# A change to a kernel

A Trainium2 kernel in raw Bass. Each change is traced through the code before it is run; then its result is given, and at the end why.

## The inputs

From the reference program:

~~~python
D_MODEL = 2048
BATCH = 1
SEQ = 512
DEPTH = 1
D_MIX = D_MODEL
W_POOL = D_MIX // 4
W_CONV = D_MIX // 4
W_DSA = D_MIX // 4
W_NSA = D_MIX - W_POOL - W_CONV - W_DSA
HEAD_DIM = 128
POOL_WINDOWS = (2, 4, 8, 16)
N_POOL_GROUPS = len(POOL_WINDOWS)
POOL_GROUP = W_POOL // N_POOL_GROUPS
CONV_WIDTH = 31
DSA_HEADS = W_DSA // HEAD_DIM
IDX_HEADS = 8
IDX_DIM = 64
DSA_TOPK_MAX = 256
NSA_HEADS = W_NSA // HEAD_DIM
NSA_CMP_BLOCK = 32
NSA_CMP_STRIDE = 16
NSA_SEL_BLOCK = 64
NSA_SEL_TOPK = 16
NSA_WINDOW = 512
Q_BLOCK = 128
D_FF = ((8 * D_MODEL + 3 * 256 - 1) // (3 * 256)) * 256
DN_ALPHA = (2 * DEPTH) ** 0.25
DN_BETA = (8 * DEPTH) ** -0.25
ATTN_SCALE = HEAD_DIM ** -0.5
IDX_SCALE = (IDX_HEADS * IDX_DIM) ** -0.5
IN_SIZES = (
    W_POOL,
    W_CONV, W_CONV,
    W_DSA, HEAD_DIM, HEAD_DIM,
    IDX_HEADS * IDX_DIM, IDX_DIM, IDX_HEADS,
    W_NSA,
    HEAD_DIM, HEAD_DIM,
    HEAD_DIM, HEAD_DIM,
    HEAD_DIM, HEAD_DIM,
    NSA_HEADS * 3,
)
def setup_inputs(seed: int = 0) -> dict:
    key = jax.random.key(seed)
    ks = jax.random.split(key, 24)
    L = DEPTH
    def nrm(k, shape, scale):
        return jax.random.normal(k, shape, jnp.float32) * scale
    return {
        'x': nrm(ks[0], (BATCH, SEQ, D_MODEL), 1.0),
        'w_in': nrm(ks[1], (L, D_MODEL, D_IN), D_MODEL ** -0.5),
        'w_out': nrm(ks[2], (L, D_MIX, D_MODEL), D_MIX ** -0.5 * DN_BETA),
        'pool_w': nrm(ks[3], (L, N_POOL_GROUPS, POOL_GROUP, POOL_GROUP), POOL_GROUP ** -0.5),
        'pool_scale': 1.0 + nrm(ks[4], (L, W_POOL), 0.1),
        'conv_w': nrm(ks[5], (L, CONV_WIDTH, W_CONV), CONV_WIDTH ** -0.5),
        'conv_b': nrm(ks[6], (L, W_CONV), 0.02),
        'conv_ln_g': 1.0 + nrm(ks[7], (L, W_CONV), 0.05),
        'conv_ln_b': nrm(ks[8], (L, W_CONV), 0.02),
        'conv_pw_w': nrm(ks[9], (L, W_CONV, W_CONV), W_CONV ** -0.5),
        'conv_pw_b': nrm(ks[10], (L, W_CONV), 0.02),
        'cmp_pos_k': nrm(ks[11], (L, NSA_CMP_BLOCK, HEAD_DIM), 0.1),
        'cmp_pos_v': nrm(ks[12], (L, NSA_CMP_BLOCK, HEAD_DIM), 0.1),
        'cmp_k_w1': nrm(ks[13], (L, NSA_CMP_BLOCK * HEAD_DIM, HEAD_DIM), (NSA_CMP_BLOCK * HEAD_DIM) ** -0.5),
        'cmp_k_w2': nrm(ks[14], (L, HEAD_DIM, HEAD_DIM), HEAD_DIM ** -0.5),
        'cmp_v_w1': nrm(ks[15], (L, NSA_CMP_BLOCK * HEAD_DIM, HEAD_DIM), (NSA_CMP_BLOCK * HEAD_DIM) ** -0.5),
        'cmp_v_w2': nrm(ks[16], (L, HEAD_DIM, HEAD_DIM), HEAD_DIM ** -0.5),
        'ln1_g': 1.0 + nrm(ks[17], (L, D_MODEL), 0.05),
        'ln1_b': nrm(ks[18], (L, D_MODEL), 0.02),
        'ln2_g': 1.0 + nrm(ks[19], (L, D_MODEL), 0.05),
        'ln2_b': nrm(ks[20], (L, D_MODEL), 0.02),
        'w_gate_up': nrm(ks[21], (L, D_MODEL, 2 * D_FF), D_MODEL ** -0.5),
        'w_down': nrm(ks[22], (L, D_FF, D_MODEL), D_FF ** -0.5 * DN_BETA),
    }
def setup_inputs(seed=0):
    import zlib
    import numpy as np
    out = dict(_drawn_inputs(seed))
    spreads = {}
    factors = {'conv_b': 8.0,
     'conv_ln_g': 6.256,
     'conv_ln_b': 24.303,
     'conv_pw_b': 8.0,
     'cmp_pos_k': 8.0,
     'cmp_pos_v': 7.445,
     'cmp_k_w1': 4.116,
     'cmp_k_w2': 4.119,
     'ln1_b': 2.731,
     'ln2_b': 2.875,
     'pool_scale': 3.813}
    for name, (base, spread) in spreads.items():
        noise = np.random.default_rng([zlib.crc32(name.encode()), seed]).standard_normal(out[name].shape)
        drawn = base * np.exp(spread * noise) if base else spread * noise
        out[name] = jnp.asarray(drawn.astype(out[name].dtype))
    for name, factor in factors.items():
        out[name] = (out[name] * factor).astype(out[name].dtype)
    return out
~~~

## The kernel

This version passes the check below. Parts that the changes do not touch are left out, as marked.

~~~python
from contextlib import ExitStack
import numpy as np
import concourse.bass as bass
from concourse import mybir
F32 = mybir.dt.float32
F32R = mybir.dt.float32r
ALU = mybir.AluOpType
ACT = mybir.ActivationFunctionType
AX = mybir.AxisListType
P = 128
SEQ = 512
D_MODEL = 2048
KT = D_MODEL // P
TT = SEQ // P
D_FF = 5632
HEADS = 4
IDX_HEADS, IDX_DIM = 8, 64
TOPK = min(256, SEQ // 4)
CONV_WIDTH = 31
CMP_BLOCK, CMP_STRIDE = 32, 16
N_CMP = (SEQ - CMP_BLOCK) // CMP_STRIDE + 1
ALPHA = 2.0 ** 0.25
LN_EPS = 1e-5
ATTN_SCALE = float(P) ** -0.5
IDX_SCALE = float(IDX_HEADS * IDX_DIM) ** -0.5
SLOPES_DSA = [2.0 ** -(2 * h + 1) for h in range(HEADS)]
SLOPES_NSA = [2.0 ** -(2 * h + 2) for h in range(HEADS)]
MASKED = -1e30
PICKED = -3e38
SLAB = 2048
C_POOL, C_A, C_G, C_DQ, C_IQ, C_IK, C_NQ, C_NG = 0, 512, 1024, 1536, 2304, 2816, 2888, 4168
W_IKW, W_NG = IDX_DIM + IDX_HEADS, 3 * HEADS
N_IDX, N_IKWG, N_CONV, N_POOL, N_QKV = 0, 4, 5, 13, 17
N_IN = 33
N_OUT = 16
FF_CHUNKS = D_FF // P
FF_GROUPS = FF_CHUNKS // 4
S_IQ, S_IKWG, S_CONV, S_SPARE, S_POOL, S_DQ, S_DK, S_DV, S_NQ = 0, 4, 5, 9, 10, 14, 18, 19, 20
S_CK, S_CV, S_SK, S_SV, S_WK, S_WV = 24, 25, 26, 27, 28, 29
N_SLOTS = 30
CONV_OUT = [S_SPARE, S_CONV, S_CONV + 1, S_CONV + 2]
VEC_ROWS = CONV_WIDTH + 5
V_CB, V_LG, V_LB, V_PB, V_PS = range(CONV_WIDTH, VEC_ROWS)
UNITS = [(S_DQ + h, S_DK, S_DV, SLOPES_DSA[h]) for h in range(HEADS)]
for _h in range(HEADS):
    UNITS += [(S_NQ + _h, S_SK, S_SV, SLOPES_NSA[_h]), (S_NQ + _h, S_WK, S_WV, SLOPES_NSA[_h])]
N_UNITS = len(UNITS)
N_TILES = N_UNITS * TT
SLAB_OF = {S_POOL + g: N_POOL + g for g in range(4)}
SLAB_OF.update({S_DQ + s: N_QKV + s for s in range(16)})
T_SLOTS = [S_IQ, S_IQ + 1, S_IQ + 2, S_IQ + 3, S_IKWG, S_CONV + 3]
RING = len(T_SLOTS)
TURN_LAG = RING - 1
WEIGH_LAG = TURN_LAG + 2
OUT_LAG = WEIGH_LAG + 1
LO_LAG = OUT_LAG + 1
PW_BANKS = [2, 3, 6, 7]
X1_BANKS = [0, 1, 2, 3, 6, 7]
SEL_OFF = [None, 0, 2 * P, 5 * P]
MIX_ORDER = list(range(4, 8)) + list(range(0, 4)) + list(range(8, 16))
def head_of(u):
    return u if u < HEADS else HEADS + (u - HEADS) // 2
def closes_head(u):
    return u < HEADS or (u - HEADS) % 2 == 1
def build(nc, x, w_in, w_out, pool_w, pool_scale, conv_w, conv_b, conv_ln_g, conv_ln_b, conv_pw_w,
          conv_pw_b, cmp_pos_k, cmp_pos_v, cmp_k_w1, cmp_k_w2, cmp_v_w1, cmp_v_w2, ln1_g, ln1_b,
          ln2_g, ln2_b, w_gate_up, w_down, out):
    with ExitStack() as ctx:
        def sb(name, shape, dt=F32, where=ctx):
            return where.enter_context(nc.sbuf_tensor(name, shape, dt))
        def sem(name):
            return ctx.enter_context(nc.semaphore(name))
        psum = ctx.enter_context(nc.psum_tensor("psum", [P, 8, SEQ], F32))
        act_hi = sb("act_hi", [P, KT, SEQ], F32R)
        act_lo = sb("act_lo", [P, KT, SEQ], F32R)
        w_hi = sb("w_hi", [P, 2, SLAB], F32R)
        w_lo = sb("w_lo", [P, 2, SLAB], F32R)
        raw = sb("raw", [P, 2, SLAB])
        stats = sb("stats", [P, TT, 4, 6])
        moments = sb("moments", [P, TT, 2])
        rstd = sb("rstd", [P, TT])
# ... lines 82 to 87 left out
            def sbm(name, shape):
                return sb(name, shape, F32, mixing)
# ... lines 90 to 113 left out
        acc = sb("acc", [P, TT, D_MODEL], F32, feed)
        ln_g = sb("ln_g", [P, D_MODEL], F32, feed)
        ln_b = sb("ln_b", [P, D_MODEL], F32, feed)
        h_hi = sb("h_hi", [P, 4, SEQ], F32R, feed)
        h_lo = sb("h_lo", [P, 4, SEQ], F32R, feed)
# ... lines 119 to 128 left out
        rstd_conv = proj[:, S_CONV + 3, :]
        tmp_a, tmp_b = blk[:, 0, 0:SEQ], blk[:, 0, SEQ:2 * SEQ]
        cmp_pT = blk[0:N_CMP, :, :].rearrange("c a b -> c (a b)").rearrange("c (h s) -> c h s", h=HEADS)
        late_hi = [act_hi[:, 4 * c:4 * c + 4, :].rearrange("p k n -> p (k n)") for c in range(2)]
        late_lo = [act_lo[:, 4 * c:4 * c + 4, :].rearrange("p k n -> p (k n)") for c in range(2)]
        raw_loaded = [sem(f"raw_loaded{i}") for i in range(2)]
        aux_used = sem("aux_used")
        split_begun = sem("split_begun")
        hi_done = sem("hi_done")
        split_done = sem("split_done")
        slab_done = sem("slab_done")
# ... lines 140 to 197 left out
        tile_done = sem("tile_done")
        tile_added = sem("tile_added")
        var_ready = sem("var_ready")
        std_done = sem("std_done")
        rstd_ready = sem("rstd_ready")
        xn_ready = sem("xn_ready")
        gained = sem("gained")
        x1_ready = [sem(f"x1_ready{i}") for i in range(TT)]
# ... lines 206 to 213 left out
        y_ready = [sem(f"y_ready{i}") for i in range(TT)]
# ... lines 215 to 221 left out
        N_AUX = 6
        FF0 = N_IN + N_OUT
        TILES0 = 8
        def copied(eng, n):
            eng.wait_ge(bank_free[n % 2], n // 2 + 1)
        def tile_ready(eng, group, slab, i):
            if i < TT - 1:
                eng.wait_ge(tile_done, group * (TT - 1) + (i + 1))
            else:
                eng.wait_ge(slab_done, slab + 1)
        def aux_slot(a):
            return (N_IN + a) % 2
        block = ctx.enter_context(nc.Block())
        @block.sync
        def _(sp):
            def load(slot, src, shape_k):
                dst = raw[:, slot, 0:shape_k * (SLAB // shape_k)].rearrange("p (k n) -> p k n", k=shape_k)
                nc.sync.dma_start(dst, src).then_inc(raw_loaded[slot], 16)
            def x_tile(i):
                nc.sync.dma_start(x_nat[:, i, :], x_dram[:, i, :]).then_inc(x_loaded[i], 16)
# ... lines 242 to 267 left out
            def pairs(count, first, column):
                with sp.Fori(0, count) as c:
                    sp.wait_ge(split_done, 2 * c + (first - 1))
                    load(1, win[:, :, bass.ds(c * (2 * P) + column, P)], KT)
                    sp.wait_ge(split_done, 2 * c + first)
                    load(0, win[:, :, bass.ds(c * (2 * P) + (column + P), P)], KT)
# ... lines 274 to 300 left out
            with sp.Fori(1, 4) as n:
                for kq in range(4):
                    sp.wait_ge(split_done, 4 * n + (N_IN + kq - 1))
                    load((kq + 1) % 2, wout[:, 4 * kq:4 * kq + 4, bass.ds(n * SEQ, SEQ)], 4)
            def gate_up(first, chunk):
                for u in range(2):
                    sp.wait_ge(split_done, first + (u - 1))
                    load((u + 1) % 2, wgu[:, :, bass.ds(chunk * P + u * D_FF, P)], KT)
            def down(first, group):
                for n in range(4):
                    sp.wait_ge(split_done, first + (n - 1))
                    load((n + 1) % 2, wdown[:, bass.ds(group * 4, 4), n * SEQ:(n + 1) * SEQ], 4)
            gate_up(FF0, 0)
            gate_up(FF0 + 2, 1)
            for i in range(TT):
                sp.wait_ge(x1_ready[i], 1)
            nc.sync.dma_start(ln_g[:, :], ln2_g.to_broadcast([P, D_MODEL])).then_inc(ln_loaded, 16)
            nc.sync.dma_start(ln_b[:, :], ln2_b.to_broadcast([P, D_MODEL])).then_inc(ln_loaded, 16)
            with sp.Fori(0, FF_GROUPS - 1) as g:
                gate_up(g * 12 + (FF0 + 4), g * 4 + 2)
# ... lines 321 to 331 left out
            for h in range(2):
                sp.wait_ge(y_ready[TT - 1], h + 1)
                cols = slice(h * D_MODEL // 2, (h + 1) * D_MODEL // 2)
                nc.sync.dma_start(out_dram[:, TT - 1, cols], acc[:, TT - 1, cols]).then_inc(stored, 16)
            sp.wait_ge(stored, 16 * (TT + 1))
        @block.gpsimd
        def _(pool):
            nc.gpsimd.memset(ident[:, :], 0.0).then_inc(const_ready, 1)
            pool.wait_ge(const_ready, 1)
            nc.gpsimd.affine_select(out=ident[:, :], in_=ident[:, :], compare_op=ALU.not_equal, fill=1.0,
                                    base=0, pattern=[[-1, P]], channel_multiplier=1).then_inc(ident_ready, 1)
            def split(slot, loads, n, words=SLAB):
                pool.wait_ge(raw_loaded[slot], loads)
                if not (isinstance(n, int) and n < 2):
                    pool.wait_ge(slab_done, n - 1)
                nc.gpsimd.sem_inc(split_begun, 1)
                nc.gpsimd.tensor_scalar(w_hi[:, slot, 0:words], raw[:, slot, 0:words], 1.0, 1.0,
                                        ALU.mult, ALU.mult).then_inc(hi_done, 1)
                pool.wait_ge(hi_done, n + 1)
                nc.gpsimd.tensor_tensor(w_lo[:, slot, 0:words], raw[:, slot, 0:words],
                                        w_hi[:, slot, 0:words].bitcast(F32), ALU.subtract).then_inc(split_done, 1)
            split(0, 16, 0)
            nc.gpsimd.iota(dist[:, :], pattern=[[1, SEQ]], base=-(SEQ - P), channel_multiplier=-1,
                           allow_small_or_imprecise_dtypes=True).then_inc(const_ready, 1)
            pool.wait_ge(const_ready, 2)
            nc.gpsimd.affine_select(out=dist[:, :], in_=dist[:, :], compare_op=ALU.is_ge, fill=MASKED,
                                    base=SEQ - P, pattern=[[-1, SEQ]], channel_multiplier=1).then_inc(const_ready, 1)
            nc.gpsimd.iota(cmp_dist[:, :], pattern=[[-P, TT], [CMP_STRIDE, N_CMP]], base=CMP_BLOCK - 1,
                           channel_multiplier=-1, allow_small_or_imprecise_dtypes=True).then_inc(const_ready, 1)
            pool.wait_ge(const_ready, 4)
            nc.gpsimd.affine_select(out=cmp_dist[:, :], in_=cmp_dist[:, :], compare_op=ALU.is_ge, fill=MASKED,
                                    base=-(CMP_BLOCK - 1), pattern=[[P, TT], [-CMP_STRIDE, N_CMP]],
# ... lines 364 to 381 left out
            def normalise(g):
                u, i = g // TT, g % TT
                p = proj[:, T_SLOTS[g % RING], 0:(i + 1) * P]
                inv = row_inv[:, g % RING:g % RING + 1]
                pool.wait_ge(inv_ready, g + 1)
                if u < HEADS:
                    ins = nc.gpsimd.tensor_scalar(p, p, inv, 1.0, ALU.mult, ALU.mult)
                else:
                    col = W_IKW + 3 * ((u - HEADS) // 2) + 1 + (u - HEADS) % 2
                    ins = nc.gpsimd.tensor_scalar(p, p, inv, iwg[:, i, col:col + 1], ALU.mult, ALU.mult)
                ins.then_inc(prob_ready, 1)
            def split_piece(m, c):
# ... lines 394 to 403 left out
                if c == 3:
                    pool.wait_ge(piece_lo, n_piece)
                    nc.gpsimd.sem_inc(hi_done, 1)
                    nc.gpsimd.sem_inc(split_done, 1)
            pool.wait_ge(gates_ready, 1)
            for g in range(N_TILES):
                normalise(g)
                if g >= TT and g % TT == 0 and g <= 8 * TT:
                    split_piece((g // TT - 1) // 4, (g // TT - 1) % 4)
            def split_pairs(first, end):
                with pool.Fori(first, end) as c:
                    split(1, c * 16 + (odd + 16), 2 * c + N_IN)
                    split(0, c * 16 + (even + 16), 2 * c + (N_IN + 1))
            def add_bias(i, half, done):
                pool.wait_ge(gained, TT * half + i + 1)
                nc.gpsimd.tensor_tensor(acc[:, i, :], acc[:, i, :], ln_b[:, :], ALU.add).then_inc(done[i], 1)
            ff_pair = N_OUT // 2
            split_pairs(1, ff_pair)
            split(1, odd + 16 * (ff_pair + 1), FF0)
            add_bias(0, 0, x1_ready)
            split(0, even + 16 * (ff_pair + 1), FF0 + 1)
            add_bias(2, 0, x1_ready)
            pairs = (N_OUT + 12 * FF_GROUPS) // 2
            split_pairs(ff_pair + 1, pairs - 1)
            n_late = N_IN + 2 * (pairs - 1)
            pool.wait_ge(slab_done, n_late - 2)
            for c, loads in ((0, odd + 16 * pairs), (1, even + 16 * pairs)):
                pool.wait_ge(raw_loaded[1 - c], loads)
                nc.gpsimd.tensor_scalar(late_hi[c], raw[:, 1 - c, :], 1.0, 1.0, ALU.mult, ALU.mult).then_inc(hi_done, 1)
                pool.wait_ge(hi_done, n_late + c + 1)
                nc.gpsimd.tensor_tensor(late_lo[c], raw[:, 1 - c, :], late_hi[c].bitcast(F32),
                                        ALU.subtract).then_inc(split_done, 1)
            for i in range(TT - 1):
                add_bias(i, 1, y_ready)
        @block.tensor
        def _(pe):
            def passes(out_ap, stat_hi, stat_lo, mov_hi, mov_lo, first, last):
                nc.tensor.matmul(out_ap, stat_hi, mov_hi, start=first, stop=False)
                nc.tensor.matmul(out_ap, stat_hi, mov_lo, start=False, stop=False)
                return nc.tensor.matmul(out_ap, stat_lo, mov_hi, start=False, stop=last)
            pe.wait_ge(ident_ready, 1)
            def turn_x(i):
                pe.wait_ge(x_loaded[i], 16)
                for q in range(4):
                    g = 4 * i + q
                    if g >= 6:
                        pe.wait_ge(xt_lo, g - 5)
                    for k in range(4):
                        mm = nc.tensor.transpose(psum[:, 2 + g % 6, k * P:(k + 1) * P],
                                                 x_nat[:, i, (4 * q + k) * P:(4 * q + k + 1) * P], ident[:, :])
                    mm.then_inc(xt_done, 1)
            def feature_slab(bank, slot, ready, m=P):
                pe.wait_ge(split_done, ready)
                for k in range(KT):
                    cols = slice(k * m, (k + 1) * m)
                    mm = passes(psum[0:m, bank, :], w_hi[:, slot, cols], w_lo[:, slot, cols],
                                act_hi[:, k, :], act_lo[:, k, :], k == 0, k == KT - 1)
                return mm
            def proj_slab(n, m=P, free=None):
                parity = n % 2 if isinstance(n, int) else None
                if free is not None:
                    pe.wait_ge(bank_free[parity], free)
                feature_slab(parity, parity, n + 1, m).then_inc(slab_done, 1)
            def proj_pairs(first, count):
                with pe.Fori(0, count) as c:
                    for b in (1, 0):
                        pe.wait_ge(bank_free[b], c + ((first - 1) // 2 + (1 - b)))
                        feature_slab(b, b, 2 * c + (first + 2 - b)).then_inc(slab_done, 1)
# ... lines 472 to 528 left out
            def aux_wait(a):
                slot = aux_slot(a)
                pe.wait_ge(raw_loaded[slot], 16 * (N_IN // 2 + (2 if slot == 0 else 0) + a // 2 + 1))
                return slot
# ... lines 533 to 570 left out
            def scores(g):
                q, k, _, _ = UNITS[g // TT]
                i = g % TT
                if g < 2:
                    pe.wait_ge(mix_split, 4)
                else:
                    pe.wait_ge(scored, g - 1)
                nc.tensor.matmul(psum[:, 2 + g % 2, 0:(i + 1) * P], proj[:, q, i * P:(i + 1) * P],
                                 proj[:, k, 0:(i + 1) * P], start=True, stop=True).then_inc(qk_done, 1)
            def turn(g):
                i = g % TT
                pe.wait_ge(prob_ready, g + 1)
                if g < 2:
                    pe.wait_ge(mix_split, 8)
                else:
                    pe.wait_ge(pt_ready, g - 1)
                for j in range(i + 1):
                    mm = nc.tensor.transpose(psum[:, 4 + g % 2, j * P:(j + 1) * P],
                                             proj[:, T_SLOTS[g % RING], j * P:(j + 1) * P], ident[:, :])
                mm.then_inc(tr_done, 1)
# ... lines 591 to 623 left out
                        mm.then_inc(cmp_t, 1)
            pe.wait_ge(mix_split, 16)
            nc.tensor.sem_inc(tile_added, TILES0)
            def token_slabs(bank0, slots, first, hi, lo, tiles, added):
                for s, slot in enumerate(slots):
                    pe.wait_ge(split_done, first + (s + 1))
                    for i in range(TT):
                        if s == 0:
                            pe.wait_ge(tile_added, added + (i + 1))
                        for k in range(4):
                            t = tiles * s + k
                            toks, cols = slice(i * P, (i + 1) * P), slice(k * SEQ, (k + 1) * SEQ)
                            out_ap = psum[:, bank0 + i, :]
                            first_mm = s == 0 and k == 0
                            last_mm = s == len(slots) - 1 and k == 3
                            nc.tensor.matmul(out_ap, hi[:, t, toks], w_hi[:, slot, cols], start=first_mm, stop=False)
                            nc.tensor.matmul(out_ap, lo[:, t, toks], w_hi[:, slot, cols], start=False, stop=False)
                            mm = nc.tensor.matmul(out_ap, hi[:, t, toks], w_lo[:, slot, cols],
                                                  start=False, stop=last_mm)
                        if i == TT - 1:
                            mm.then_inc(slab_done, 1)
                        elif s == len(slots) - 1:
                            mm.then_inc(tile_done, 1)
            with pe.Fori(0, 2) as c:
                for half in range(2):
                    token_slabs(4 * half, (1, 0, 1, 0), 8 * c + (N_IN + 4 * half), act_hi, act_lo, 4,
                                8 * c + 4 * half)
            def turn_x1(i):
                pe.wait_ge(x1_ready[i], 1)
                for q in range(4):
                    e = 4 * i + q
                    if e >= 6:
                        pe.wait_ge(x1_lo, e - 5)
                    for k in range(4):
                        mm = nc.tensor.transpose(psum[:, X1_BANKS[e % 6], k * P:(k + 1) * P],
                                                 acc[:, i, (4 * q + k) * P:(4 * q + k + 1) * P], ident[:, :])
                    mm.then_inc(x1_t, 1)
            def hidden(j, first, free=None):
                if free is not None:
                    pe.wait_ge(hid_ready, free)
                for u in range(2):
                    feature_slab(4 + 2 * (j % 2) + u, (u + 1) % 2, first + (u + 1)).then_inc(slab_done, 1)
            def down(first, group):
                pe.wait_ge(hid_lo, group * 4 + 4)
                for n in range(4):
                    token_slabs(0, ((n + 1) % 2,), first + n, h_hi, h_lo, 0,
                                group * 16 + (4 * n + TILES0 + 4 * 4 - 4))
            for half in range(2):
                turn_x1(2 * half)
                turn_x1(2 * half + 1)
                pe.wait_ge(x1_lo, 8 * half + 8)
                toks = slice(half * half_toks, (half + 1) * half_toks)
                for u in range(2):
                    pe.wait_ge(split_done, FF0 + 1 + u)
                    for k in range(KT):
                        cols = slice(k * P, (k + 1) * P)
                        mm = passes(psum[:, 4 + u, toks], w_hi[:, (u + 1) % 2, cols], w_lo[:, (u + 1) % 2, cols],
                                    act_hi[:, k, toks], act_lo[:, k, toks], k == 0, k == KT - 1)
                    if half == 1:
                        mm.then_inc(slab_done, 1)
            hidden(1, FF0 + 2)
            with pe.Fori(0, FF_GROUPS - 1) as g:
# ... lines 686 to 695 left out
            def token_tile(bank, i, w_h, w_l, ks):
                toks = slice(i * P, (i + 1) * P)
                for k in ks:
                    cols = slice(k * SEQ, (k + 1) * SEQ)
                    out_ap = psum[:, bank, :]
                    nc.tensor.matmul(out_ap, h_hi[:, k, toks], w_h[:, cols], start=k == 0, stop=False)
                    nc.tensor.matmul(out_ap, h_lo[:, k, toks], w_h[:, cols], start=False, stop=False)
                    mm = nc.tensor.matmul(out_ap, h_hi[:, k, toks], w_l[:, cols], start=False, stop=k == 3)
                return mm
# ... lines 705 to 723 left out
        def _(act):
# ... lines 725 to 730 left out
            def copy_out(n, slot, scale=1.0, rows=P):
                act.wait_ge(slab_done, n + 1)
                nc.scalar.activation(proj[0:rows, slot, :], psum[0:rows, n % 2, :], ACT.Copy,
                                     scale=scale).then_inc(bank_free[n % 2], 1)
            def conv_gate(c):
                n = N_CONV + 2 * c
                act.wait_ge(slab_done, n + 1)
                nc.scalar.activation(proj[:, S_CONV + c, :], psum[:, n % 2, :], ACT.Sigmoid)\
                    .then_inc(bank_free[n % 2], 1)
# ... lines 740 to 801 left out
            def exponentials(g):
                u, w = g // TT, (g % TT + 1) * P
                act.wait_ge(max_ready, g + 1)
                nc.scalar.activation(proj[:, T_SLOTS[g % RING], 0:w], proj[:, T_SLOTS[g % RING], 0:w], ACT.Exp,
                                     bias=neg_max[:, g % RING:g % RING + 1], scale=UNITS[u][3],
                                     accum_out=row_sum[:, g % RING:g % RING + 1]).then_inc(exp_done, 1)
            def turned(g):
                u, i = g // TT, g % TT
                act.wait_ge(tr_done, g + 1)
                if i == 0 and u >= 2:
                    act.wait_ge(pv_done, u - 1)
                dst = pt[:, u % 2, :].rearrange("p (b s) -> p b s", s=P)[:, i:i + 3 * i + 1:3, :]
                nc.scalar.copy(dst, psum[:, 4 + g % 2, 0:(i + 1) * P].rearrange("p (b s) -> p b s", s=P))\
                    .then_inc(pt_ready, 1)
            def head_out(u):
                if closes_head(u):
                    o = head_of(u)
                    act.wait_ge(pv_done, u + 1)
                    nc.scalar.copy(act_hi[:, MIX_ORDER[8 + o], :], psum[:, 6 + o % 2, :]).then_inc(mix_hi, 1)
            for g in range(N_TILES + OUT_LAG):
# ... lines 822 to 825 left out
                if g >= OUT_LAG and (g - OUT_LAG) % TT == TT - 1:
                    head_out((g - OUT_LAG) // TT)
            def deviation(i, half):
                act.wait_ge(var_ready, TT * half + i + 1)
                nc.scalar.activation(std[:, i:i + 1], moments[:, i, 1:2], ACT.Sqrt, bias=eps[:, :])\
                    .then_inc(std_done, 1)
            def normal(i, half):
                act.wait_ge(rstd_ready, TT * half + i + 1)
                nc.scalar.activation(acc[:, i, :], acc[:, i, :], ACT.Identity, bias=shift[:, i:i + 1],
                                     scale=rstd[:, i:i + 1]).then_inc(xn_ready, 1)
            deviation(0, 0)
            for i in range(1, TT):
                deviation(i, 0)
                normal(i - 1, 0)
            normal(TT - 1, 0)
            for i in range(TT):
                for q in range(4):
                    e = 4 * i + q
                    act.wait_ge(x1_t, e + 1)
                    nc.scalar.copy(act_hi[:, 4 * q:4 * q + 4, i * P:(i + 1) * P],
                                   psum[:, X1_BANKS[e % 6], :].rearrange("p (k s) -> p k s", k=4)).then_inc(x1_hi, 1)
            for i in range(TT):
                nc.scalar.mul(acc[:, i, :], acc[:, i, :], ALPHA).then_inc(scaled, 1)
            def gate(j, q, slab):
                act.wait_ge(slab_done, slab + 1)
                if not isinstance(q, int) or q >= 2:
                    act.wait_ge(hid_ready, q - 1)
                nc.scalar.activation(silu_g[:, j % 2, :], psum[:, 4 + 2 * (j % 2), :], ACT.Silu).then_inc(silu_done, 1)
            def hidden_hi(j, q):
                act.wait_ge(hid_ready, q + 1)
                nc.scalar.copy(h_hi[:, j % 4, :], hid[:, j % 2, :]).then_inc(hid_hi, 1)
            gate(0, 0, FF0)
            hidden_hi(0, 0)
# ... lines 859 to 878 left out
        def _(ve):
            chain = [0]
            def link(ins):
                chain[0] += 1
                ins.then_inc(dve, 1)
                ve.wait_ge(dve, chain[0])
# ... lines 885 to 898 left out
            def conv_value(c):
                n = N_CONV + 2 * c + 1
                copied(ve, n - 1)
                ve.wait_ge(slab_done, n + 1)
                nc.vector.tensor_tensor(proj[:, S_CONV + c, :], psum[:, n % 2, :], proj[:, S_CONV + c, :],
                                        ALU.mult).then_inc(bank_free[n % 2], 1)
# ... lines 905 to 998 left out
            def mix_lo(m, bank, **affine):
                lo, hi = act_lo[:, MIX_ORDER[m], :], act_hi[:, MIX_ORDER[m], :].bitcast(F32)
                ve.wait_ge(mix_hi, m + 1)
                if affine:
                    ins = nc.vector.scalar_tensor_tensor(out=lo, in0=psum[:, bank, :], in1=hi, op1=ALU.subtract,
                                                         **affine)
                else:
                    ins = nc.vector.tensor_tensor(lo, psum[:, bank, :], hi, ALU.subtract)
                ins.then_inc(mix_split, 1)
# ... lines 1008 to 1039 left out
            def inverse(g):
                inv = row_inv[:, g % RING:g % RING + 1]
                ve.wait_ge(exp_done, g + 1)
                link(nc.vector.tensor_scalar(inv, row_sum[:, g % RING:g % RING + 1], 1e-30, None, ALU.max))
                nc.vector.reciprocal(inv, inv).then_inc(inv_ready, 1)
            def compressed_probs():
                ve.wait_ge(cmp_exp, HEADS)
                link(nc.vector.tensor_reduce(cmp_r[:, :], rows, AX.X, ALU.add))
                link(nc.vector.tensor_scalar(cmp_r[:, :], cmp_r[:, :], 1e-30, None, ALU.max))
                link(nc.vector.reciprocal(cmp_r[:, :], cmp_r[:, :]))
                gates = iwg[:, :, W_IKW:].rearrange("p i (h b) -> p h i b", b=3)[:, :, :, 0]
                r = cmp_r[:, :].rearrange("p (h i) -> p h i", h=HEADS)
                link(nc.vector.tensor_tensor(r, r, gates, ALU.mult))
                nc.vector.tensor_tensor(rows, rows, cmp_r[:, :].unsqueeze(2).to_broadcast([P, 16, N_CMP]),
                                        ALU.mult).then_inc(cmp_prob, 1)
# ... lines 1055 to 1070 left out
            def add_out(n, i):
                cols = acc[:, i, n * SEQ:(n + 1) * SEQ]
                tile_ready(ve, n, N_IN + 4 * n + 3, i)
                nc.vector.scalar_tensor_tensor(out=cols, in0=cols, scalar=ALPHA, in1=psum[:, 4 * (n % 2) + i, :],
                                               op0=ALU.mult, op1=ALU.add).then_inc(tile_added, 1)
                ve.wait_ge(tile_added, TILES0 + 4 * n + i + 1)
                link(nc.vector.bn_stats(stats[:, i, n, :], cols))
            def add_down(group, slab, n, i, with_stats=False):
                cols = acc[:, i, n * SEQ:(n + 1) * SEQ]
                tile_ready(ve, group * 4 + (4 + n), slab + n, i)
                nc.vector.tensor_tensor(cols, cols, psum[:, i, :], ALU.add).then_inc(tile_added, 1)
                if with_stats:
                    ve.wait_ge(tile_added, group * 16 + (TILES0 + 16 + 4 * n + i + 1))
                    link(nc.vector.bn_stats(stats[:, i, n, :], cols))
            def moments_of(i):
                nc.vector.bn_aggr(moments[:, i, :], stats[:, i, :, :].rearrange("p n s -> p (n s)"))\
                    .then_inc(var_ready, 1)
            def rstd_of(i, half):
                ve.wait_ge(std_done, TT * half + i + 1)
                link(nc.vector.reciprocal(rstd[:, i:i + 1], std[:, i:i + 1]))
                nc.vector.scalar_tensor_tensor(out=shift[:, i:i + 1], in0=moments[:, i, 0:1], scalar=-1.0,
                                               in1=rstd[:, i:i + 1], op0=ALU.mult, op1=ALU.mult)\
                    .then_inc(rstd_ready, 1)
            def gain(i, half):
                ve.wait_ge(xn_ready, TT * half + i + 1)
                nc.vector.tensor_tensor(acc[:, i, :], acc[:, i, :], ln_g[:, :], ALU.mult).then_inc(gained, 1)
            def bias(i, half, done):
                ve.wait_ge(gained, TT * half + i + 1)
                nc.vector.tensor_tensor(acc[:, i, :], acc[:, i, :], ln_b[:, :], ALU.add).then_inc(done[i], 1)
            def x1_split(i):
                for q in range(4):
                    e = 4 * i + q
                    here = (slice(None), slice(4 * q, 4 * q + 4), slice(i * P, (i + 1) * P))
                    ve.wait_ge(x1_hi, e + 1)
                    nc.vector.tensor_tensor(act_lo[here],
                                            psum[:, X1_BANKS[e % 6], :].rearrange("p (k s) -> p k s", k=4),
                                            act_hi[here].bitcast(F32), ALU.subtract).then_inc(x1_lo, 1)
            ve.wait_ge(resid_loaded, 16)
            for n in range(3):
                for i in range(TT):
                    add_out(n, i)
            ve.wait_ge(ln_loaded, 32)
            for i in range(TT):
                add_out(3, i)
                moments_of(i)
                if i >= 1:
                    rstd_of(i - 1, 0)
                if i >= 2:
                    gain(i - 2, 0)
            rstd_of(3, 0)
            bias(1, 0, x1_ready)
            x1_split(0)
            x1_split(1)
            gain(2, 0)
            gain(3, 0)
            bias(3, 0, x1_ready)
            x1_split(2)
            x1_split(3)
            def hidden(j, q, slab):
                ve.wait_ge(slab_done, slab + 1)
                ve.wait_ge(silu_done, q + 1)
                if not isinstance(q, int) or q >= 2:
                    ve.wait_ge(hid_lo, q - 1)
                nc.vector.tensor_tensor(hid[:, j % 2, :], psum[:, 5 + 2 * (j % 2), :], silu_g[:, j % 2, :],
                                        ALU.mult).then_inc(hid_ready, 1)
            def hidden_lo(j, q):
                ve.wait_ge(hid_hi, q + 1)
                nc.vector.tensor_tensor(h_lo[:, j % 4, :], hid[:, j % 2, :], h_hi[:, j % 4, :].bitcast(F32),
                                        ALU.subtract).then_inc(hid_lo, 1)
# ... lines 1140 to 1166 left out
            for i in range(TT):
                for n in (2, 3):
                    if i < TT - 1:
                        ve.wait_ge(tile_done, finished + 2 * i + (n - 2) + 1)
                    else:
                        ve.wait_ge(slab_done, slab + n + 1)
                    cols = acc[:, i, n * SEQ:(n + 1) * SEQ]
                    nc.vector.tensor_tensor(cols, cols, psum[:, 4 * (n - 2) + i, :], ALU.add).then_inc(tile_added, 1)
                    ve.wait_ge(tile_added, added + 2 * i + (n - 2) + 1)
                    link(nc.vector.bn_stats(stats[:, i, n, :], cols))
                moments_of(i)
                if i >= 1:
                    gain(i - 1, 1)
                rstd_of(i, 1)
            last_t = TT - 1
            ve.wait_ge(rstd_ready, 2 * TT)
            for h in range(2):
                cols = slice(h * D_MODEL // 2, (h + 1) * D_MODEL // 2)
                y = acc[:, last_t, cols]
                link(nc.vector.scalar_tensor_tensor(out=y, in0=y, scalar=moments[:, last_t, 0:1], in1=ln_g[:, cols],
                                                    op0=ALU.subtract, op1=ALU.mult))
                nc.vector.scalar_tensor_tensor(out=y, in0=y, scalar=rstd[:, last_t:last_t + 1], in1=ln_b[:, cols],
                                               op0=ALU.mult, op1=ALU.add).then_inc(y_ready[last_t], 1)
_INS = ["x", "w_in", "w_out", "pool_w", "pool_scale", "conv_w", "conv_b", "conv_ln_g", "conv_ln_b",
        "conv_pw_w", "conv_pw_b", "cmp_pos_k", "cmp_pos_v", "cmp_k_w1", "cmp_k_w2", "cmp_v_w1",
        "cmp_v_w2", "ln1_g", "ln1_b", "ln2_g", "ln2_b", "w_gate_up", "w_down"]
def kernel(**inputs):
# ... lines 1194 to 1197 left out
    for name in _INS:
        a = np.ascontiguousarray(inputs[name])
        arrays[f"in_{name}"] = a
        args.append(nc.dram_tensor(f"in_{name}", a.shape, mybir.dt.from_np(a.dtype), kind="ExternalInput").ap())
    out = nc.dram_tensor("out", (1, SEQ, D_MODEL), F32, kind="ExternalOutput").ap()
# ... lines 1203 to 1206 left out
~~~

## The check

Each version is built for the chip and then run in the instruction-level simulator with its race detector on. The run must end, and the outputs must be finite and agree with the reference within bounds. A version can fail by a data race, a semaphore race, a deadlock, NaN or inf, wrong values, a read of memory that it has not written, or a refusal by the build. The simulator fills memory that was never written with NaN and refuses most reads of bytes that still belong to an earlier tile.

## Change 1, to the kernel above

~~~diff
--- before.py
+++ after.py
@@ -129,6 +129,7 @@
         rstd_conv = proj[:, S_CONV + 3, :]
         tmp_a, tmp_b = blk[:, 0, 0:SEQ], blk[:, 0, SEQ:2 * SEQ]
         cmp_pT = blk[0:N_CMP, :, :].rearrange("c a b -> c (a b)").rearrange("c (h s) -> c h s", h=HEADS)
+        spare_slot = (h_hi[:, :, :].rearrange("p k n -> p (k n)"), h_lo[:, :, :].rearrange("p k n -> p (k n)"))
         late_hi = [act_hi[:, 4 * c:4 * c + 4, :].rearrange("p k n -> p (k n)") for c in range(2)]
         late_lo = [act_lo[:, 4 * c:4 * c + 4, :].rearrange("p k n -> p (k n)") for c in range(2)]
         raw_loaded = [sem(f"raw_loaded{i}") for i in range(2)]
@@ -229,6 +230,8 @@
                 eng.wait_ge(tile_done, group * (TT - 1) + (i + 1))
             else:
                 eng.wait_ge(slab_done, slab + 1)
+        def affine_count(i, half):
+            return i - 1 if half == 0 else i + 3
         def aux_slot(a):
             return (N_IN + a) % 2
         block = ctx.enter_context(nc.Block())
@@ -311,6 +314,7 @@
                     sp.wait_ge(split_done, first + (n - 1))
                     load((n + 1) % 2, wdown[:, bass.ds(group * 4, 4), n * SEQ:(n + 1) * SEQ], 4)
             gate_up(FF0, 0)
+            sp.wait_ge(split_done, FF0 + 2)
             gate_up(FF0 + 2, 1)
             for i in range(TT):
                 sp.wait_ge(x1_ready[i], 1)
@@ -340,16 +344,19 @@
             pool.wait_ge(const_ready, 1)
             nc.gpsimd.affine_select(out=ident[:, :], in_=ident[:, :], compare_op=ALU.not_equal, fill=1.0,
                                     base=0, pattern=[[-1, P]], channel_multiplier=1).then_inc(ident_ready, 1)
-            def split(slot, loads, n, words=SLAB):
+            def split(slot, loads, n, words=SLAB, dst=None, used=-1):
+                hi, lo = dst or (w_hi[:, slot, 0:words], w_lo[:, slot, 0:words])
                 pool.wait_ge(raw_loaded[slot], loads)
-                if not (isinstance(n, int) and n < 2):
-                    pool.wait_ge(slab_done, n - 1)
+                if used == -1 and not (isinstance(n, int) and n < 2):
+                    used = n - 1
+                if not (isinstance(used, int) and used <= 0):
+                    pool.wait_ge(slab_done, used)
                 nc.gpsimd.sem_inc(split_begun, 1)
-                nc.gpsimd.tensor_scalar(w_hi[:, slot, 0:words], raw[:, slot, 0:words], 1.0, 1.0,
-                                        ALU.mult, ALU.mult).then_inc(hi_done, 1)
+                nc.gpsimd.tensor_scalar(hi, raw[:, slot, 0:words], 1.0, 1.0, ALU.mult, ALU.mult)\
+                    .then_inc(hi_done, 1)
                 pool.wait_ge(hi_done, n + 1)
-                nc.gpsimd.tensor_tensor(w_lo[:, slot, 0:words], raw[:, slot, 0:words],
-                                        w_hi[:, slot, 0:words].bitcast(F32), ALU.subtract).then_inc(split_done, 1)
+                nc.gpsimd.tensor_tensor(lo, raw[:, slot, 0:words], hi.bitcast(F32), ALU.subtract)\
+                    .then_inc(split_done, 1)
             split(0, 16, 0)
             nc.gpsimd.iota(dist[:, :], pattern=[[1, SEQ]], base=-(SEQ - P), channel_multiplier=-1,
                            allow_small_or_imprecise_dtypes=True).then_inc(const_ready, 1)
@@ -415,24 +422,20 @@
                     split(1, c * 16 + (odd + 16), 2 * c + N_IN)
                     split(0, c * 16 + (even + 16), 2 * c + (N_IN + 1))
             def add_bias(i, half, done):
-                pool.wait_ge(gained, TT * half + i + 1)
+                pool.wait_ge(gained, affine_count(i, half))
                 nc.gpsimd.tensor_tensor(acc[:, i, :], acc[:, i, :], ln_b[:, :], ALU.add).then_inc(done[i], 1)
             ff_pair = N_OUT // 2
-            split_pairs(1, ff_pair)
-            split(1, odd + 16 * (ff_pair + 1), FF0)
-            add_bias(0, 0, x1_ready)
-            split(0, even + 16 * (ff_pair + 1), FF0 + 1)
+            split_pairs(1, ff_pair - 1)
+            split(1, odd + 16 * ff_pair, FF0 - 2)
+            split(0, even + 16 * ff_pair, FF0 - 1, dst=spare_slot, used=0)
+            split(0, even + 16 * (ff_pair + 1), FF0, used=FF0 - 2)
+            split(1, odd + 16 * (ff_pair + 1), FF0 + 1, used=FF0)
             add_bias(2, 0, x1_ready)
             pairs = (N_OUT + 12 * FF_GROUPS) // 2
             split_pairs(ff_pair + 1, pairs - 1)
             n_late = N_IN + 2 * (pairs - 1)
-            pool.wait_ge(slab_done, n_late - 2)
             for c, loads in ((0, odd + 16 * pairs), (1, even + 16 * pairs)):
-                pool.wait_ge(raw_loaded[1 - c], loads)
-                nc.gpsimd.tensor_scalar(late_hi[c], raw[:, 1 - c, :], 1.0, 1.0, ALU.mult, ALU.mult).then_inc(hi_done, 1)
-                pool.wait_ge(hi_done, n_late + c + 1)
-                nc.gpsimd.tensor_tensor(late_lo[c], raw[:, 1 - c, :], late_hi[c].bitcast(F32),
-                                        ALU.subtract).then_inc(split_done, 1)
+                split(1 - c, loads, n_late + c, dst=(late_hi[c], late_lo[c]), used=n_late - 2)
             for i in range(TT - 1):
                 add_bias(i, 1, y_ready)
         @block.tensor
@@ -624,7 +627,7 @@
                         mm.then_inc(cmp_t, 1)
             pe.wait_ge(mix_split, 16)
             nc.tensor.sem_inc(tile_added, TILES0)
-            def token_slabs(bank0, slots, first, hi, lo, tiles, added):
+            def token_slabs(bank0, slots, first, hi, lo, tiles, added, stops=True):
                 for s, slot in enumerate(slots):
                     pe.wait_ge(split_done, first + (s + 1))
                     for i in range(TT):
@@ -635,29 +638,49 @@
                             toks, cols = slice(i * P, (i + 1) * P), slice(k * SEQ, (k + 1) * SEQ)
                             out_ap = psum[:, bank0 + i, :]
                             first_mm = s == 0 and k == 0
-                            last_mm = s == len(slots) - 1 and k == 3
+                            last_mm = stops and s == len(slots) - 1 and k == 3
                             nc.tensor.matmul(out_ap, hi[:, t, toks], w_hi[:, slot, cols], start=first_mm, stop=False)
                             nc.tensor.matmul(out_ap, lo[:, t, toks], w_hi[:, slot, cols], start=False, stop=False)
                             mm = nc.tensor.matmul(out_ap, hi[:, t, toks], w_lo[:, slot, cols],
                                                   start=False, stop=last_mm)
                         if i == TT - 1:
                             mm.then_inc(slab_done, 1)
-                        elif s == len(slots) - 1:
+                        elif stops and s == len(slots) - 1:
                             mm.then_inc(tile_done, 1)
-            with pe.Fori(0, 2) as c:
-                for half in range(2):
-                    token_slabs(4 * half, (1, 0, 1, 0), 8 * c + (N_IN + 4 * half), act_hi, act_lo, 4,
-                                8 * c + 4 * half)
+            for n in range(3):
+                token_slabs(4 * (n % 2), (1, 0, 1, 0), N_IN + 4 * n, act_hi, act_lo, 4, 4 * n)
+            token_slabs(4, (1, 0), N_IN + 12, act_hi, act_lo, 4, 12, stops=False)
             def turn_x1(i):
                 pe.wait_ge(x1_ready[i], 1)
                 for q in range(4):
                     e = 4 * i + q
                     if e >= 6:
                         pe.wait_ge(x1_lo, e - 5)
+                    elif e >= 4:
+                        pe.wait_ge(tile_added, TILES0 + 12 + (e - 2) + 1)
                     for k in range(4):
                         mm = nc.tensor.transpose(psum[:, X1_BANKS[e % 6], k * P:(k + 1) * P],
                                                  acc[:, i, (4 * q + k) * P:(4 * q + k + 1) * P], ident[:, :])
                     mm.then_inc(x1_t, 1)
+            last_slabs = ((8, w_hi[:, 1, :], w_lo[:, 1, :]), (12,) + spare_slot)
+            pe.wait_ge(split_done, FF0 - 1)
+            for i in range(TT):
+                if i == TT - 1:
+                    turn_x1(0)
+                for s, (t, w_h, w_l) in enumerate(last_slabs):
+                    if s == 1:
+                        pe.wait_ge(split_done, FF0)
+                    for k in range(4):
+                        toks, cols = slice(i * P, (i + 1) * P), slice(k * SEQ, (k + 1) * SEQ)
+                        out_ap = psum[:, 4 + i, :]
+                        nc.tensor.matmul(out_ap, act_hi[:, t + k, toks], w_h[:, cols], start=False, stop=False)
+                        nc.tensor.matmul(out_ap, act_lo[:, t + k, toks], w_h[:, cols], start=False, stop=False)
+                        mm = nc.tensor.matmul(out_ap, act_hi[:, t + k, toks], w_l[:, cols],
+                                              start=False, stop=s == 1 and k == 3)
+                    if i == TT - 1:
+                        mm.then_inc(slab_done, 1)
+                    elif s == 1:
+                        mm.then_inc(tile_done, 1)
             def hidden(j, first, free=None):
                 if free is not None:
                     pe.wait_ge(hid_ready, free)
@@ -668,17 +691,19 @@
                 for n in range(4):
                     token_slabs(0, ((n + 1) % 2,), first + n, h_hi, h_lo, 0,
                                 group * 16 + (4 * n + TILES0 + 4 * 4 - 4))
+            turn_x1(1)
             for half in range(2):
-                turn_x1(2 * half)
-                turn_x1(2 * half + 1)
                 pe.wait_ge(x1_lo, 8 * half + 8)
                 toks = slice(half * half_toks, (half + 1) * half_toks)
-                for u in range(2):
-                    pe.wait_ge(split_done, FF0 + 1 + u)
+                for v in range(2):
+                    u = 1 - v if half == 0 else v
+                    pe.wait_ge(split_done, FF0 + 1 + v)
                     for k in range(KT):
                         cols = slice(k * P, (k + 1) * P)
-                        mm = passes(psum[:, 4 + u, toks], w_hi[:, (u + 1) % 2, cols], w_lo[:, (u + 1) % 2, cols],
+                        mm = passes(psum[:, 4 + u, toks], w_hi[:, 1 - u, cols], w_lo[:, 1 - u, cols],
                                     act_hi[:, k, toks], act_lo[:, k, toks], k == 0, k == KT - 1)
+                        if half == 0 and v == 1 and k in (KT // 2 - 1, 3 * KT // 4 - 1):
+                            turn_x1(2 if k < KT // 2 else 3)
                     if half == 1:
                         mm.then_inc(slab_done, 1)
             hidden(1, FF0 + 2)
@@ -833,17 +858,22 @@
                 act.wait_ge(rstd_ready, TT * half + i + 1)
                 nc.scalar.activation(acc[:, i, :], acc[:, i, :], ACT.Identity, bias=shift[:, i:i + 1],
                                      scale=rstd[:, i:i + 1]).then_inc(xn_ready, 1)
-            deviation(0, 0)
-            for i in range(1, TT):
-                deviation(i, 0)
-                normal(i - 1, 0)
-            normal(TT - 1, 0)
-            for i in range(TT):
+            def x1_high(i):
                 for q in range(4):
                     e = 4 * i + q
                     act.wait_ge(x1_t, e + 1)
                     nc.scalar.copy(act_hi[:, 4 * q:4 * q + 4, i * P:(i + 1) * P],
                                    psum[:, X1_BANKS[e % 6], :].rearrange("p (k s) -> p k s", k=4)).then_inc(x1_hi, 1)
+            deviation(0, 0)
+            deviation(1, 0)
+            x1_high(0)
+            deviation(2, 0)
+            x1_high(1)
+            deviation(3, 0)
+            normal(2, 0)
+            normal(3, 0)
+            x1_high(2)
+            x1_high(3)
             for i in range(TT):
                 nc.scalar.mul(acc[:, i, :], acc[:, i, :], ALPHA).then_inc(scaled, 1)
             def gate(j, q, slab):
@@ -1092,11 +1122,21 @@
                                                in1=rstd[:, i:i + 1], op0=ALU.mult, op1=ALU.mult)\
                     .then_inc(rstd_ready, 1)
             def gain(i, half):
-                ve.wait_ge(xn_ready, TT * half + i + 1)
+                ve.wait_ge(xn_ready, affine_count(i, half))
                 nc.vector.tensor_tensor(acc[:, i, :], acc[:, i, :], ln_g[:, :], ALU.mult).then_inc(gained, 1)
             def bias(i, half, done):
-                ve.wait_ge(gained, TT * half + i + 1)
+                ve.wait_ge(gained, affine_count(i, half))
                 nc.vector.tensor_tensor(acc[:, i, :], acc[:, i, :], ln_b[:, :], ALU.add).then_inc(done[i], 1)
+            def centre(i, cols, count):
+                ve.wait_ge(var_ready, count)
+                y = acc[:, i, cols]
+                link(nc.vector.scalar_tensor_tensor(out=y, in0=y, scalar=moments[:, i, 0:1], in1=ln_g[:, cols],
+                                                    op0=ALU.subtract, op1=ALU.mult))
+            def scale_and_shift(i, cols, count, done):
+                ve.wait_ge(rstd_ready, count)
+                y = acc[:, i, cols]
+                nc.vector.scalar_tensor_tensor(out=y, in0=y, scalar=rstd[:, i:i + 1], in1=ln_b[:, cols],
+                                               op0=ALU.mult, op1=ALU.add).then_inc(done[i], 1)
             def x1_split(i):
                 for q in range(4):
                     e = 4 * i + q
@@ -1110,17 +1150,20 @@
                 for i in range(TT):
                     add_out(n, i)
             ve.wait_ge(ln_loaded, 32)
-            for i in range(TT):
+            for i in range(2):
                 add_out(3, i)
                 moments_of(i)
-                if i >= 1:
-                    rstd_of(i - 1, 0)
-                if i >= 2:
-                    gain(i - 2, 0)
+                centre(i, slice(0, D_MODEL), i + 1)
+                rstd_of(i, 0)
+                scale_and_shift(i, slice(0, D_MODEL), i + 1, x1_ready)
+            x1_split(0)
+            add_out(3, 2)
+            moments_of(2)
+            add_out(3, 3)
+            moments_of(3)
+            x1_split(1)
+            rstd_of(2, 0)
             rstd_of(3, 0)
-            bias(1, 0, x1_ready)
-            x1_split(0)
-            x1_split(1)
             gain(2, 0)
             gain(3, 0)
             bias(3, 0, x1_ready)
@@ -1178,15 +1221,10 @@
                 if i >= 1:
                     gain(i - 1, 1)
                 rstd_of(i, 1)
-            last_t = TT - 1
-            ve.wait_ge(rstd_ready, 2 * TT)
             for h in range(2):
                 cols = slice(h * D_MODEL // 2, (h + 1) * D_MODEL // 2)
-                y = acc[:, last_t, cols]
-                link(nc.vector.scalar_tensor_tensor(out=y, in0=y, scalar=moments[:, last_t, 0:1], in1=ln_g[:, cols],
-                                                    op0=ALU.subtract, op1=ALU.mult))
-                nc.vector.scalar_tensor_tensor(out=y, in0=y, scalar=rstd[:, last_t:last_t + 1], in1=ln_b[:, cols],
-                                               op0=ALU.mult, op1=ALU.add).then_inc(y_ready[last_t], 1)
+                centre(TT - 1, cols, 2 * TT)
+                scale_and_shift(TT - 1, cols, 2 * TT, y_ready)
 _INS = ["x", "w_in", "w_out", "pool_w", "pool_scale", "conv_w", "conv_b", "conv_ln_g", "conv_ln_b",
         "conv_pw_w", "conv_pw_b", "cmp_pos_k", "cmp_pos_v", "cmp_k_w1", "cmp_k_w2", "cmp_v_w1",
         "cmp_v_w2", "ln1_g", "ln1_b", "ln2_g", "ln2_b", "w_gate_up", "w_down"]
~~~

### Trace

1. Hunks in order.
- `spare_slot`: a flat view of `h_hi`/`h_lo`, [128, 2048].
- `affine_count`: new counts for `xn_ready` and `gained`.
- SP: an extra wait `split_done >= FF0 + 2` (51) before `gate_up(FF0 + 2, 1)`.
- Pool `split`: gains `dst` and `used`. Slab 48 goes to the spare; slabs 49 and 50 swap slots; the late slabs use `split`.
- PE: the out projection is unrolled. Its last group is cut in two, with `turn_x1(0)` before tile 3. The hidden half 0 runs up first, with `turn_x1(2)` and `turn_x1(3)` inside.
- ACT: `x1_high` is interleaved with `deviation`; `normal` runs only for tiles 2 and 3 in the first half.
- DVE: `centre`/`scale_and_shift` for tiles 0 and 1 and for the final tile; `add_out` is reordered.

2. Do load counts and raw slots match? FF0 = 49 and ff_pair = 8. The loop now ends at c=6 (slabs 45, 46). Then `split(1, odd + 16 * ff_pair, FF0 - 2)` has the count that c=7 gave, and slab 48 likewise. SP loads gate into raw 1 at split_done 48 (slab 47 has read it), and up into raw 0 at 49 (slab 48 has read it). Pool takes raw 0 as number 49, then raw 1 as number 50. The next gate load into raw 1 would by itself wait only for 50, which does not cover slab 50's read. The added wait for 51 covers it.

3. Are weight slots free when written? Slab 47 into slot 1 waits slab_done 46, so slab 45 is finished. Slab 49 into slot 0 has `used=FF0-2` = 47, so slab 46 is finished. Slab 50 into slot 1 has `used=FF0` = 49; slab 47's last read is tile 3, which raises 48 and then 49. Slab 51 (slot 1) waits 50, the gate in half 1; slab 52 (slot 0) waits 51, the up. All hold.

4. Is the spare safe, since `used=0` skips the wait? Pool has already passed slab_done 46 for slab 47. PE raised that only after `mix_split >= 16`, so the mixing scope's work behind the sixteen splits is over. The allocation lines between the scopes are left out, but `acc` in the same scope is already in use by `add_out` at that time. The next writer of `h_hi` is ACT's `hidden_hi`, behind slab_done 50 and `hid_ready`; the spare's last read raised 49. `h_lo` follows `hid_hi`. The spare is clear at both ends.

5. Does `split` handle its arguments? For n = 0 or 1, `used` stays -1 and no wait is issued. For a loop expression, `used` becomes n-1 and is not an int, so the wait is issued. pairs = 74 and n_late = 179; the late splits wait 177 as before, and hi_done 180 and 181 match. `split_begun` gains two increments at the very end, and a `>=` wait on an earlier count is already met by then.

6. PE counts. Groups 0 to 2 pass `added` 0, 4, 8 and group 3 passes 12, equal to the old `8 * c + 4 * half`. With `stops=False`, slabs 45 and 46 raise slab_done to 46 and 47 without tile_done. The last block raises tile_done to 10, 11, 12 for tiles 0 to 2, and slab_done to 48, 49 at tile 3. `tile_ready` for group 3 wants 9+i+1 and 49. The t values 8 and 12 are rows kq=2 and 3. Slab 48's data is waited for by `split_done, FF0`.

7. Does `turn_x1(0)` damage an open sum? Its banks are 0, 1, 2, 3, while the open sum is bank 7. The Trainium skill's PSUM page says a first matmul clears bits only in its own bank and quadrants, so bank 7 keeps its bits. Banks 0-3 held group 2, whose adds precede `x1_ready[0]` on DVE. `turn_x1(1)`: e=4 (bank 6) waits tile_added 23 = 8+12+3, tile 2's add; e=5 (bank 7) waits 24, tile 3's. e=6 and 7 reuse banks 0 and 1 behind x1_lo 1 and 2. In half 0 with bank 4 open, e=8..15 use banks 2, 3, 6, 7, 0, 1, 2, 3: never 4 or 5.

8. Does overwriting `act_hi` hit tile 3's operands? `x1_high(0)` writes tokens 0:128 of all 16 rows, while tile 3 reads 384:512. All reads of 0:128 come before the transposes on PE, and matmuls complete in program order, so `x1_t` orders them. `x1_high(1)` writes 128:256 after all group 3 matmuls. During half 0, PE reads 0:256 while ACT and DVE write 256:512. These bytes are disjoint, and half 1 waits `x1_lo >= 16`.

9. Bank 4 or 5 against DVE: tiles 0 and 1 were added before `x1_split(0)`, and PE waits x1_lo 8. Up goes with `w_hi[:, 1 - u]` = slot 0 into bank 5, gate with slot 1 into bank 4, as loaded. Half 0 waits 50 then 51; half 1 needs nothing more. Half 1 runs u=0 first, so slab_done 50 means gate and 51 means up, matching `gate` and `hidden`. Half 1's clearing of the bank's bits is harmless to finished half-0 columns.

10. Could the four engines lock? DVE: add 0, moments, centre, `rstd_of(0)` (ACT's deviation 0), x1_ready[0]; the same for tile 1 with deviation 1. PE runs tiles 0-2 without DVE, then waits x1_ready[0], turns, and finishes tile 3. ACT `x1_high(0)` needs only those turns; DVE `x1_split(0)` follows, then add 2 and add 3 (slab_done 49). ACT deviation 2 sees var_ready 3. PE turns e=4..7 and ACT copies them without needing `rstd_of(2)`. DVE `x1_split(1)` ends, `rstd_of(2)` finds std_done 3, and deviation 3 gives 4. `normal(2)`, `normal(3)` and the gains follow. Pool reaches `add_bias(2)` after slab 50's split, which needs only slab_done 49. PE waits for x1_ready[2] at k=7 of the gate; nothing before `add_bias(2)` needs that gate. SP's wait for 51 is met earlier. The ln1 loads lie before the printed wout loop. No cycle appears.

11. Affine counts. xn_ready: `normal(2)` gives 1 and `normal(3)` gives 2, against `i - 1` = 1, 2. gained has the same values, and `bias(3)` waits 2. Second half: `i + 3` = 3, 4, 5 for tiles 0-2, for both semaphores. ACT's second-half `normal` calls are left out, but they wait on rstd_ready, still 4 per half.

12. DVE read-after-write. `centre` waits var_ready for the mean and `link` before `scale_and_shift`, which waits rstd_ready. `bn_stats` is linked before centre overwrites acc. (y - mean) * g * rstd + b is the same norm. The final tile waits var_ready 8, then rstd_ready 8; both total 8. All operands are SBUF and full-partition.

13. `ln_g`/`ln_b` reload: SP waits all four x1_ready, each after its tile's last use of both. ACT's ALPHA scaling follows x1_t 16, hence every transpose and bias. Both are ordered.

14. The riskiest new access is slab 48's split into `h_hi`/`h_lo` without its own wait. It closes by the preceding split's `pool.wait_ge(slab_done, used)` at 46 and PE's `mix_split >= 16`. Next is x1 overwriting `act_hi` before tile 3, closed by disjoint tokens. No fault is found; the forecast is that the version passes, with residual risk in the left-out scope and count lines.

Verdict before the run: it passes the check (chance of passing: 90 in 100).

### Result

The version passed the check.

## Why change 1 passed

A near version failed with a data race:

~~~text
RaceCondition: Single-core race (core 0)
READ(raw) without proper synchronization with prior op WRITE(raw) that updates raw_loaded1 to 464, but this READ only waited on raw_loaded1 >= 448. The prior op is SDMA packets on HWDGE queue of SP (qSPDynamicHW) engines 0,1,2,3,4,5,6,7,8,9,10,11,12,13,14,15 (#73 on engine 0).
Prior Instruction I-251 :  SP DMACopy wait:S[split_done]>=50 out=[dt.float32@raw_set+2048:[[4096, 128], [128, 16], [1, 128]]] in=[dt.float32@in_w_gate_up_set+128:[[11264, 128], [1441792, 16], [1, 128]]] queue=qSPDynamicHW mode=Copy oob_is_err=True cce_op=AluOpType.bypass single_packet=False ant_dge_precooked=True  update:S[raw_loaded1]+=16
[cut]
~~~

From that version to this one:

~~~diff
--- before.py
+++ after.py
@@ -315,4 +315,5 @@
                     load((n + 1) % 2, wdown[:, bass.ds(group * 4, 4), n * SEQ:(n + 1) * SEQ], 4)
             gate_up(FF0, 0)
+            sp.wait_ge(split_done, FF0 + 2)
             gate_up(FF0 + 2, 1)
             for i in range(TT):
~~~

The easiest place to break was the reload of raw slot 1 at the start of the feed-forward part. `gate_up(FF0, 0)` puts gate in raw 1 and up in raw 0. Pool now splits raw 0 first, as slab 49 (`split_done` 50), and raw 1 second, as slab 50 (`split_done` 51). The first load of `gate_up(FF0 + 2, 1)` refills raw 1, yet by itself waits only for `first + (u - 1)` = 50. At 50 Pool may not yet have read gate chunk 0 from raw 1.

The near version lacked `sp.wait_ge(split_done, FF0 + 2)`. Its message names I-251: it waits `split_done>=50`, reads `w_gate_up` at offset 128 (gate chunk 1), writes the second raw slot and raises `raw_loaded1` to 464. The racing read had waited only for 448. The message does not name the reader; it is likely Pool's split of slab 50. The added line makes SP wait for 51, after that split's last read of raw 1.

The kernel before the change needed no such line: it split raw 1 first, as FF0, so 50 already covered that read.

The rule comes from the code and the message: a raw slot may be refilled only on a count that covers its last reader's read. The pass shows this order in the simulator; a chip run was not run.

The trace in hindsight. The forecast was right. Step 2 decided it: "would by itself wait only for 50, which does not cover slab 50's read". The near version's message shows exactly that wait on I-251. Step 14 ranked the spare-slot write as the riskiest access, while the run points to the raw 1 refill that step 2 had closed. Left-out lines carried part of step 4 (scope allocation), step 8 (the value of `half_toks`), step 10 (where the ln1 loads stand) and step 11 (second-half `normal` calls). The pass settles these for the simulator's check only.

To carry over. When a change swaps the order in which two buffer slots are consumed under one shared completion counter, recount for each refill which value the slot's last reader now raises, since a formula that fitted the old order can release the slot one step early.
